# A change to a kernel

A Trainium2 kernel in Tile. Each change is traced through the code before it is run; then its result is given, and at the end why.

## The inputs

From the reference program:

~~~python
D_MODEL = 1024
BATCH = 1
SEQ = 2048
DEPTH = 1
DEC_BATCH = 8
DEC_SEQ = 8
PAST_LEN = 2048
PAGE_SIZE = 128
ATTN_WIDTH = D_MODEL // 2
POOL_WIDTH = D_MODEL - ATTN_WIDTH
HEAD_DIM = 64
N_HEADS = ATTN_WIDTH // HEAD_DIM
N_KV_HEADS = 2
GROUP = N_HEADS // N_KV_HEADS
WINDOW = 128
BLOCK = 128
ROPE_THETA = 10000.0
POOL_WINDOWS = (2, 4, 8, 16)
N_POOL_GROUPS = len(POOL_WINDOWS)
POOL_CG = POOL_WIDTH // N_POOL_GROUPS
POOL_BUF = max(POOL_WINDOWS) - 1
D_FF = 4 * D_MODEL
PLE_DIM = 256
EPS = 1e-6
Q_COLS = N_HEADS * HEAD_DIM
KV_COLS = N_KV_HEADS * HEAD_DIM
IN_COLS = Q_COLS + 2 * KV_COLS + POOL_WIDTH
NEG = -1e30
kernel_name = "hymba_pool_swa_sink_decoder_step"
_drawn_inputs = setup_inputs
def setup_inputs(seed: int = 0) -> dict:
    key = jax.random.key(seed)
    ks = jax.random.split(key, 24)
    f32 = jnp.float32
    nrm = lambda k, s: jax.random.normal(k, s, f32)
    gain = lambda k, n: 1.0 + 0.1 * nrm(k, (DEPTH, n))
    return {
        "x_prompt": nrm(ks[0], (BATCH, SEQ, D_MODEL)),
        "x_sample": nrm(ks[1], (DEC_BATCH, DEC_SEQ, D_MODEL)),
        "state_k": nrm(ks[2], (DEPTH, DEC_BATCH, WINDOW, N_KV_HEADS, HEAD_DIM)),
        "state_v": nrm(ks[3], (DEPTH, DEC_BATCH, WINDOW, N_KV_HEADS, HEAD_DIM)),
        "state_pool": nrm(ks[4], (DEPTH, DEC_BATCH, POOL_BUF, POOL_WIDTH)),
        "p_prompt": nrm(ks[5], (DEPTH, BATCH, SEQ, PLE_DIM)),
        "p_sample": nrm(ks[6], (DEPTH, DEC_BATCH, DEC_SEQ, PLE_DIM)),
        "w_in": nrm(ks[7], (DEPTH, D_MODEL, IN_COLS)) * D_MODEL ** -0.5,
        "attn_sinks": 0.5 * nrm(ks[8], (DEPTH, N_HEADS)),
        "pool_w": nrm(ks[9], (DEPTH, N_POOL_GROUPS, POOL_CG, POOL_CG)) * POOL_CG ** -0.5,
        "pool_scale": gain(ks[10], POOL_WIDTH),
        "g_attn_out": gain(ks[11], ATTN_WIDTH),
        "g_pool_out": gain(ks[12], POOL_WIDTH),
        "w_out": nrm(ks[13], (DEPTH, ATTN_WIDTH + POOL_WIDTH, D_MODEL)) * (ATTN_WIDTH + POOL_WIDTH) ** -0.5,
        "g_pre_mix": gain(ks[14], D_MODEL),
        "g_post_mix": gain(ks[15], D_MODEL),
        "g_pre_mlp": gain(ks[16], D_MODEL),
        "g_post_mlp": gain(ks[17], D_MODEL),
        "w_up": nrm(ks[18], (DEPTH, D_MODEL, D_FF)) * D_MODEL ** -0.5,
        "w_down": nrm(ks[19], (DEPTH, D_FF, D_MODEL)) * D_FF ** -0.5,
        "w_ple": nrm(ks[20], (DEPTH, PLE_DIM, D_MODEL)) * PLE_DIM ** -0.5,
        "w_ple_gate": nrm(ks[21], (DEPTH, D_MODEL, D_MODEL)) * D_MODEL ** -0.5,
        "b_ple_gate": 0.01 * nrm(ks[22], (DEPTH, D_MODEL)),
    }
def setup_inputs(seed=0):
    import zlib
    import numpy as np
    out = dict(_drawn_inputs(seed))
    spreads = {}
    factors = {'attn_sinks': 8.0, 'b_ple_gate': 57.55}
    for name, (base, spread) in spreads.items():
        noise = np.random.default_rng([zlib.crc32(name.encode()), seed]).standard_normal(out[name].shape)
        drawn = base * np.exp(spread * noise) if base else spread * noise
        out[name] = __import__('jax').numpy.asarray(drawn.astype(out[name].dtype))
    for name, factor in factors.items():
        out[name] = (out[name] * factor).astype(out[name].dtype)
    return out
~~~

## The kernel

This version passes the check below. Parts that the changes do not touch are left out, as marked.

~~~python
# ... lines 1 to 4 stand in the diff
from concourse import mybir
from concourse._compat import with_exitstack
F32 = mybir.dt.float32
F32R = mybir.dt.float32r
BF16 = mybir.dt.bfloat16
AF = mybir.ActivationFunctionType
ALU = mybir.AluOpType
PSUM = bass.MemoryType.PSUM
P = 128
D = 1024
SEQ = 2048
NDEC = 8
TDEC = 8
NS = NDEC * TDEC
PAST = 2048
WIN = 128
HD = 64
NH = 8
DFF = 4096
INC = 1280
PLE = 256
EPS = 1e-6
NEG = -1e30
NT = SEQ // P
POOL_W = (2, 4, 8, 16)
HALO = 15
# ... lines 31 to 39 stand in the diff
def constant_table():
    c = np.zeros((P, C_COLS), np.float32)
    p = np.arange(P)[:, None]
    j = np.arange(256)[None, :]
    c[:, C_MASK : C_MASK + 256] = np.where((j > p) & (j <= p + P), 0.0, NEG)
    b4, t = p // 32, p % 8
    for q in range(2):
        o = C_SMASK + q * 192
        js = np.arange(P)[None, :]
        c[:, o : o + P] = np.where(js > t, 0.0, NEG)
        jn = np.arange(NS)[None, :]
        ok = (jn // TDEC == q * 4 + b4) & (jn % TDEC <= t)
        c[:, o + P : o + 192] = np.where(ok, 0.0, NEG)
# ... lines 53 to 65 stand in the diff
    return np.concatenate([cos, cos, -sin, sin], axis=1)
@with_exitstack
def trunk(ctx: ExitStack, tc: tile.TileContext, i: dict, o: dict):
    nc = tc.nc
    V, A, G, T, SY = nc.vector, nc.scalar, nc.gpsimd, nc.tensor, nc.sync
# ... lines 71 to 74 left out
    w_in, w_out, w_up, w_down = (i[n][0] for n in ("w_in", "w_out", "w_up", "w_down"))
    w_ple, w_gate = i["w_ple"][0], i["w_ple_gate"][0]
    yp = o["y_prompt"][0]
    ys = o["y_sample"].rearrange("b t d -> (b t) d")
    def xrows(t):
        return xs if t < 0 else xp[t * P : (t + 1) * P]
# ... lines 81 to 96 stand in the diff
        w = sum(tn(t) for t in ts)
        mixd.append(dp.tile([P, 8, w], F32, name=f"mixd{b}"))
        order = [t for t in ts if t >= 0] + [t for t in ts if t < 0]
        off = 0
        for t in order:
            where[t] = (b, off)
            off += tn(t)
    def lo_of(out, full, hi):
        V.tensor_tensor(out=out, in0=full, in1=hi.bitcast(F32), op=ALU.subtract)
    def mm3(ps, lhs, rhs, first, last):
        T.matmul(ps, lhs[0], rhs[0], start=first, stop=False)
        T.matmul(ps, lhs[0], rhs[1], start=False, stop=False)
        T.matmul(ps, lhs[1], rhs[0], start=False, stop=last)
    def rstd_of(pool, ss, n, dim, cols=1):
        r = pool.tile([P, cols], F32, tag="rst", bufs=6, name="rst")
        G.tensor_scalar(out=r[:n], in0=ss, scalar1=1.0 / dim, scalar2=EPS, op0=ALU.mult, op1=ALU.add)
        q = pool.tile([P, cols], F32, tag="rsq", bufs=6, name="rsq")
# ... lines 114 to 151 stand in the diff
            V.tensor_tensor(out=pr, in0=pr, in1=raw[:, 512:1024].rearrange("p (g d) -> p g d", g=4), op=ALU.mult)
            A.copy(out=pw[:, 0], in_=pr)
            lo_of(pw[:, 1], pr, pw[:, 0])
        vps = []
        for r in range(3):
            vp = ca.tile([P, 2, 2, 192], F32R, name=f"vp{r}")
            G.memset(vp.bitcast(F32), 0.0)
            vps.append(vp)
# ... lines 160 to 189 stand in the diff
                        (wi[k][:, 0, c0 : c0 + cw], wi[k][:, 1, c0 : c0 + cw]),
# ... lines 191 to 262 stand in the diff
                sm = over.pool.tile([P, 4], F32, tag="sm", bufs=2, name="sm")
                for h2 in range(2):
                    sc = scp.tile([P, 2, 256], F32, tag="sc", name="sc")
                    for e in range(2):
# ... lines 267 to 290 left out
                es = over.pool.tile([P, 4], F32, tag="es", bufs=2, name="es")
                V.tensor_tensor(out=es, in0=nm, in1=sinkb[:, g * 4 : g * 4 + 4], op=ALU.add)
                A.activation(out=es, in_=es, func=AF.Exp)
                V.tensor_tensor(out=es, in0=es, in1=sm, op=ALU.add)
# ... lines 295 to 300 stand in the diff
                        T.transpose(ps[:, hh % 2, hh // 2, :], pr[:, hh, kb * P : (kb + 1) * P], ident)
                    pt = over.pool.tile([P, 2, 2, 2 * P], F32R, tag="pt", bufs=3, name="pt")
# ... lines 303 to 308 stand in the diff
                        vs = slice(64 - 64 * e, 192 - 64 * e)
                        mm3(
                            ov,
                            (vp[:, g, 0, vs], vp[:, g, 1, vs]),
                            (pt[:, 0, e], pt[:, 1, e]),
# ... lines 314 to 319 stand in the diff
            n = tn(t)
            nb, w = (NDEC, TDEC) if t < 0 else (1, P)
# ... lines 322 to 330 stand in the diff
                V.tensor_copy(ux[:, :, :, :HALO], ps[:, :, :ns].rearrange("p g (b j) -> p g b j", b=nb))
            elif t == 0:
                V.memset(ux[:, :, :, :HALO], 0.0)
            else:
                V.tensor_copy(ux[:, :, :, :HALO], state["ux"][:, :, :, P : P + HALO])
            ps = tr.tile([P, 4, P], F32, tag="tr", name="tru")
            for g in range(4):
                T.transpose(ps[:, g, :n], u[:n, g * P : (g + 1) * P], ident[:n, :n])
# ... lines 339 to 374 stand in the diff
            A.copy(out=mix[:, 4:8, :n], in_=pq[:, :, :n])
            A.activation(out=sq[:, 4:8, :n], in_=pq[:, :, :n], func=AF.Square)
        def finish(t, mix, sq):
            n = tn(t)
# ... lines 379 to 384 stand in the diff
            ss = pa.tile([P, 2], F32, tag="ss2", bufs=2, name="ss2")
            V.tensor_scalar(out=ss[:n], in0=ps[:n], scalar1=1.0 / 512, scalar2=EPS, op0=ALU.mult, op1=ALU.add)
# ... lines 387 to 406 stand in the diff
            V.tensor_copy(q2[:n], qr[:n].rearrange("p (g h) d -> p h g d", g=2))
            for hh in range(4):
                T.transpose(ps[:, hh * n : (hh + 1) * n], q2[:n, hh].rearrange("p g d -> p (g d)"), ident[:n, :n])
            T.transpose(ps[:, 4 * n : 5 * n], kr[:n].rearrange("p g d -> p (g d)"), ident[:n, :n])
            for hh in range(4):
# ... lines 412 to 417 stand in the diff
                gr = slice(g * 64, g * 64 + 64)
                sc = scp.tile([P, 2, 192], F32, tag="sc", name="scs")
                for q in range(2):
                    for b4 in range(4):
# ... lines 422 to 429 left out
                    T.matmul(
                        sc[:, q, P:],
                        qT[gr, q * 4 : q * 4 + 4].rearrange("p b h t -> p (b h t)"),
                        kn[gr, :],
# ... lines 434 to 439 stand in the diff
                for q in range(2):
                    V.tensor_tensor_reduce(
                        out=pr[:, q],
                        in0=sc[:, q],
                        in1=ct[:, C_SMASK + q * 192 : C_SMASK + (q + 1) * 192],
# ... lines 445 to 450 left out
                    A.activation(out=pr[:, q], in_=pr[:, q], func=AF.Exp, scale=-1.0, bias=nm[:, q : q + 1], accum_out=sm[:, q : q + 1])
                es = sp.tile([P, 2], F32, tag="ess", bufs=2, name="ess")
                A.activation(out=es, in_=nm, func=AF.Exp, bias=ssink[:, g : g + 1])
                V.tensor_tensor(out=es, in0=es, in1=sm, op=ALU.add)
# ... lines 455 to 466 stand in the diff
                for e in range(2):
                    er = slice(e * 64, e * 64 + 64)
                    pv = ptn[:n, g].rearrange("p q (b h e t) -> p e h (q b) t", b=4, h=2, e=2)[:, e]
                    T.matmul(po[er, 2 * g : 2 * g + 2].rearrange("p c b t -> p c (b t)"), vr[:n, gc], pv, start=True, stop=False)
                    for b in range(NDEC):
                        pb = pts[:, g, b // 4].rearrange("p (b h e t) -> p e b h t", b=4, h=2, e=2)[:, e, b % 4]
                        T.matmul(po[er, 2 * g : 2 * g + 2, b, :], sv[:, b, gc], pb, start=False, stop=b == NDEC - 1)
            pf = po.rearrange("p c b t -> p c (b t)")
            A.copy(out=mix[:, 0:4, :n], in_=pf)
# ... lines 476 to 516 stand in the diff
            else:
                for k, g in enumerate(gains):
                    A.mul(out=w[:, 0, k], in_=raw[:, k], mul=g)
                    V.scalar_tensor_tensor(
                        out=w[:, 1, k], in0=raw[:, k], scalar=g, in1=w[:, 0, k].bitcast(F32), op0=ALU.mult, op1=ALU.subtract
# ... lines 522 to 528 stand in the diff
            A.activation(out=junk[:n], in_=src, func=AF.Square, accum_out=ss[:n])
            return rstd_of(pb, ss[:n], n, D)
        def transposed(src, n, dst):
            for j in range(2):
                ps = trb.tile([P, 4, P], F32, tag="tr", name="trx")
                for c in range(4):
                    T.transpose(ps[:, c, :n], src[:n, (4 * j + c) * P : (4 * j + c + 1) * P], ident[:n, :n])
                d, off = dst[j]
                A.copy(out=d[:, 0, :, off : off + n], in_=ps[:, :, :n])
                lo_of(d[:, 1, :, off : off + n], ps[:, :, :n], d[:, 0, :, off : off + n])
        for b, ts in enumerate(BLOCKS):
            order = [t for t in ts if t >= 0] + [t for t in ts if t < 0]
            halves = [order[:3], order[3:]]
            wid = [sum(tn(t) for t in h) for h in halves]
            at = {}
            for h, tl in enumerate(halves):
                off = 0
                for t in tl:
# ... lines 547 to 573 stand in the diff
                    if nh == 0:
                        zs[t] = pb.tile([P, D], F32, tag="z", bufs=6, name="z")
                    pab = [acc.tile([P, 512], F32, tag="acc", name="pab") for _ in range(2)]
                    for cg in range(2):
# ... lines 578 to 591 left out
                    if nh == 1:
# ... lines 593 to 595 left out
                        rs = sumsq(z[:n], n)
                        V.scalar_tensor_tensor(out=z[:n], in0=z[:n], scalar=rs[:n], in1=bc["g_post_mix"][:n], op0=ALU.mult, op1=ALU.mult)
                        V.tensor_tensor(out=xt[:n], in0=xt[:n], in1=z[:n], op=ALU.add)
                        G.dma_start(x1d[:n, order.index(t)], xt[:n])
                        rs = sumsq(xt[:n], n)
                        hx = z
                        V.scalar_tensor_tensor(out=hx[:n], in0=xt[:n], scalar=rs[:n], in1=bc["g_pre_mlp"][:n], op0=ALU.mult, op1=ALU.mult)
                        for cg in range(2):
                            if hf[h][cg] is None:
                                hf[h][cg] = act_tile(wid[h])
                        transposed(hx, n, [(hf[h][0], off), (hf[h][1], off)])
# ... lines 607 to 625 stand in the diff
                    h, off = at[t]
                    if g == 0:
                        zs[t] = pb.tile([P, D], F32, tag="z", bufs=6, name="z")
                    for nh in range(2):
                        ns = slice(nh * 512, nh * 512 + 512)
                        ps = acc.tile([P, 512], F32, tag="acc", name="dn")
# ... lines 632 to 645 left out
            for t in order:
                n = tn(t)
                h, off = at[t]
# ... lines 649 to 651 left out
                rs = sumsq(z[:n], n)
                V.scalar_tensor_tensor(out=z[:n], in0=z[:n], scalar=rs[:n], in1=bc["g_post_mlp"][:n], op0=ALU.mult, op1=ALU.mult)
# ... lines 654 to 660 left out
                pt = pb.tile([P, PLE], F32, tag="pt", bufs=2, name="pt")
                SY.dma_start(pt[:n], psm if t < 0 else pp[t * P : (t + 1) * P])
                ps = trb.tile([P, 2, P], F32, tag="tr", name="trp")
# ... lines 664 to 667 left out
            for nh in range(2):
                ns = slice(nh * 512, nh * 512 + 512)
                wg = [wunit([2, 512], w_gate[u * 256 : (u + 1) * 256, ns].rearrange("(k p) f -> p k f", p=P)) for u in range(4)]
                wp = wunit([2, 512], w_ple[:, ns].rearrange("(k p) f -> p k f", p=P))
                for t in order:
                    n = tn(t)
                    h, off = at[t]
                    pg = acc.tile([P, 512], F32, tag="acc", name="pg")
# ... lines 676 to 685 left out
                    pl = acc.tile([P, 512], F32, tag="acc", name="pl")
# ... lines 687 to 695 left out
                    V.tensor_tensor(out=y[:n], in0=pg[:n], in1=bc["b_ple_gate"][:n, ns], op=ALU.add)
# ... lines 697 to 716 left out
def kernel(**inputs):
# ... lines 718 to 723 left out
    arrays, ins, outs = {}, {}, {}
    for n, a in given.items():
        arrays[f"in_{n}_dram"] = a
# ... lines 727 to 733 stand in the diff
~~~

## The check

Each version is built for the chip and then run in the instruction-level simulator with its race detector on. The run must end, and the outputs must be finite and agree with the reference within bounds. A version can fail by a data race, a semaphore race, a deadlock, NaN or inf, wrong values, a read of memory that it has not written, or a refusal by the build. The simulator fills memory that was never written with NaN and refuses most reads of bytes that still belong to an earlier tile. Tile gives a tile its slot at its first write; tiles of one tag take their slots in the order in which the code first writes them, while other ready work may be reordered; a deadlock over slots is found when the kernel is built. The race detector takes semaphore waits and drains, with what follows from them, as order. Queue order serves between TensorE's matmuls and transposes, except in the row-tile case below; on another engine it does not order a compute instruction's write after an earlier compute instruction's read, whatever the distance. It also counts as data races, when nothing orders them, two engines on one PSUM bank and 32-partition quadrant, reads included; two matmuls from different row tiles of one tiling mode into one bank and quadrant; and two Pool instructions in which different Q7 cores both read or both write the same 16 partitions, the cores being counted from each operand's start partition. A wait on an engine's compute instruction covers its earlier compute instructions. Most reads of SBUF or PSUM bytes last written under another tensor's name are refused, padding included.

## Change 1, to the kernel above

~~~diff
--- before.py
+++ after.py
@@ -1,4 +1,5 @@
 from contextlib import ExitStack
+from itertools import zip_longest
 import numpy as np
 import concourse.bass as bass
 import concourse.tile as tile
@@ -31,9 +32,10 @@
 C_MASK = 0
 C_SMASK = 256
 C_ICNT = C_SMASK + 2 * 192
-C_ONE = C_ICNT + 64
-C_HOT = C_ONE + 2
+C_HOT = C_ICNT + 64
 C_COLS = C_HOT + 4
+ORDER = "f f a f p f f p a a f f f f l l f f f a f p a f f f f p f a"
+ORDER0 = "a f p a a p a f f p a f f a f f f a f a"
 BLOCKS = [[-1, 0, 1, 2, 3, 4], [5, 6, 7, 8, 9], [10, 11, 12, 13, 14, 15]]
 def tn(t):
     return NS if t < 0 else P
@@ -53,13 +55,11 @@
     for g, w in enumerate(POOL_W):
         cnt = np.minimum(np.arange(16) + 1, w).astype(np.float32)
         c[:, C_ICNT + g * 16 : C_ICNT + (g + 1) * 16] = np.float32(1.0) / cnt
-    c[:, C_ONE] = 1.0
-    c[:, C_ONE + 1] = -0.5
     c[np.arange(P), C_HOT + (np.arange(P) // TDEC) % 4] = 1.0
     return c
 def rope_table():
     half = HD // 2
-    inv = (np.float32(10000.0) ** (-np.arange(half, dtype=np.float32) / np.float32(half))).astype(np.float32)
+    inv = (10000.0 ** (-np.arange(half) / half)).astype(np.float32)
     pos = np.concatenate([np.arange(SEQ), np.tile(PAST + np.arange(TDEC), NDEC)]).astype(np.float32)
     ang = (pos[:, None] * inv[None, :]).astype(np.float32)
     cos, sin = np.cos(ang).astype(np.float32), np.sin(ang).astype(np.float32)
@@ -81,16 +81,18 @@
     cp = ctx.enter_context(tc.tile_pool(name="cp", bufs=1))
     dp = ctx.enter_context(tc.tile_pool(name="dp", bufs=1, space=bass.MemoryType.DRAM))
     ct = cp.tile([P, C_COLS], F32, name="ct")
-    SY.dma_start(ct, i["consts"])
     ident = cp.tile([P, P], F32, name="ident")
     G.memset(ident, 0.0)
     G.affine_select(out=ident, in_=ident, compare_op=ALU.not_equal, fill=1.0, base=0, pattern=[[-1, P]], channel_multiplier=1)
     identr = cp.tile([P, P], F32R, name="identr")
     V.tensor_copy(identr, ident)
     rap = cp.tile([P, NT + 1, 2], F32, name="rap")
-    gout = cp.tile([P, 8], F32, name="gout")
-    ones = ct[:, C_ONE : C_ONE + 1]
-    mhalf = ct[:, C_ONE + 1 : C_ONE + 2]
+    gains = cp.tile([P, 16], F32, name="gains")
+    gpre, gout = gains[:, 0:8], gains[:, 8:16]
+    small = cp.tile([P, 8], F32, name="small")
+    ones, mhalf = small[:, 0:1], small[:, 1:2]
+    G.memset(ones, 1.0)
+    G.memset(mhalf, -0.5)
     mixd = []
     where = {}
     for b, ts in enumerate(BLOCKS):
@@ -114,38 +116,46 @@
         G.tensor_tensor(out=q[:n], in0=r[:n], in1=mhalf[:n].to_broadcast([n, cols]) if cols > 1 else mhalf[:n], op=ALU.pow)
         return q
     with ExitStack() as sa:
+        wp = sa.enter_context(tc.tile_pool(name="wp", bufs=1))
+        fp = sa.enter_context(tc.tile_pool(name="fp", bufs=2))
         ca = sa.enter_context(tc.tile_pool(name="ca", bufs=1))
         pa = sa.enter_context(tc.tile_pool(name="pa", bufs=2))
-        tr = sa.enter_context(tc.tile_pool(name="tr", bufs=2, space=PSUM))
         mmp = sa.enter_context(tc.tile_pool(name="mmp", bufs=2, space=PSUM))
         scp = sa.enter_context(tc.tile_pool(name="scp", bufs=2, space=PSUM))
+        tr = sa.enter_context(tc.tile_pool(name="tr", bufs=2, space=PSUM))
         op = sa.enter_context(tc.tile_pool(name="op", bufs=2, space=PSUM))
-        gpre = ca.tile([P, D], F32, name="gpre")
-        SY.dma_start(gpre, i["g_pre_mix"].to_broadcast([P, D]))
+        graw = pa.tile([16, P], F32, tag="u", bufs=2, name="graw", padded_shape=[16, 512])
+        SY.dma_start(graw[0:8], i["g_pre_mix"][0].rearrange("(k p) -> k p", p=P))
+        SY.dma_start(graw[8:12], i["g_attn_out"][0].rearrange("(k p) -> k p", p=P))
+        SY.dma_start(graw[12:16], i["g_pool_out"][0].rearrange("(k p) -> k p", p=P))
+        gps = tr.tile([P, 16], F32, tag="tr", name="gps", padded_shape=[P, 512])
+        T.transpose(gps, graw, ident[:16, :16])
+        V.tensor_copy(gains, gps)
         sinkb = ca.tile([P, NH], F32, name="sinkb")
-        SY.dma_start(sinkb, i["attn_sinks"].to_broadcast([P, NH]))
         nsink = ca.tile([P, NH], F32, name="nsink")
-        V.tensor_scalar_mul(nsink, sinkb, -1.0)
-        hot = ca.tile([P, 2, 4], F32, name="hot")
-        V.tensor_tensor(
-            out=hot,
-            in0=sinkb.rearrange("p (g h) -> p g h", g=2),
-            in1=ct[:, C_HOT : C_HOT + 4].unsqueeze(1).to_broadcast([P, 2, 4]),
-            op=ALU.mult,
-        )
-        ssink = ca.tile([P, 2], F32, name="ssink")
-        V.tensor_reduce(out=ssink, in_=hot, axis=mybir.AxisListType.X, op=ALU.add)
-        nssink = ca.tile([P, 2], F32, name="nssink")
-        V.tensor_scalar_mul(nssink, ssink, -1.0)
-        wi = [ca.tile([P, 2, INC], F32R, name=f"wi{k}") for k in range(8)]
+        ssink, nssink = small[:, 2:4], small[:, 4:6]
+        def load_sinks():
+            SY.dma_start(sinkb, i["attn_sinks"].to_broadcast([P, NH]))
+            V.tensor_scalar_mul(nsink, sinkb, -1.0)
+            hot = pa.tile([P, 2, 4], F32, tag="u", bufs=2, name="hot", padded_shape=[P, 2, 256])
+            V.tensor_tensor(
+                out=hot,
+                in0=sinkb.rearrange("p (g h) -> p g h", g=2),
+                in1=ct[:, C_HOT : C_HOT + 4].unsqueeze(1).to_broadcast([P, 2, 4]),
+                op=ALU.mult,
+            )
+            V.tensor_reduce(out=ssink, in_=hot, axis=mybir.AxisListType.X, op=ALU.add)
+            V.tensor_scalar_mul(nssink, ssink, -1.0)
+        wi = [wp.tile([P, 2, INC], F32R, name=f"wi{k}") for k in range(8)]
         pw = ca.tile([P, 2, 4, P], F32R, name="pw")
         def load_w_in(k):
-            raw = over.pool.tile([P, INC], F32, tag="raw", bufs=2, name="raw")
+            raw = over.pool.tile([P, INC], F32, tag="raw", bufs=4, name="raw")
             SY.dma_start(raw, w_in[k * P : (k + 1) * P, :])
-            A.copy(out=wi[k][:, 0], in_=raw)
-            lo_of(wi[k][:, 1], raw, wi[k][:, 0])
+            g = gpre[:, k : k + 1]
+            A.mul(out=wi[k][:, 0], in_=raw, mul=g)
+            V.scalar_tensor_tensor(out=wi[k][:, 1], in0=raw, scalar=g, in1=wi[k][:, 0].bitcast(F32), op0=ALU.mult, op1=ALU.subtract)
         def load_pool_w():
-            raw = over.pool.tile([P, INC], F32, tag="raw", bufs=2, name="raw")
+            raw = over.pool.tile([P, INC], F32, tag="raw", bufs=4, name="raw")
             pr = raw[:, 0:512].rearrange("p (g d) -> p g d", g=4)
             SY.dma_start(pr, i["pool_w"][0].rearrange("g c d -> c g d"))
             SY.dma_start(raw[:, 512:1024], i["pool_scale"].to_broadcast([P, 512]))
@@ -160,30 +170,35 @@
         state = {"kp": None, "ux": None}
         class over:
             pool = None
-        def front(t):
+        def head(t):
             n = tn(t)
-            x = pa.tile([P, D], F32, tag="x", bufs=2, name="x")
+            x = fp.tile([P, D], F32, tag="x", bufs=2, name="x")
             SY.dma_start(x[:n], xrows(t))
-            cs = pa.tile([P, 128], F32, tag="cs", bufs=2, name="cs")
+            cs = fp.tile([P, 128], F32, tag="cs", bufs=2, name="cs")
             r0 = SEQ if t < 0 else t * P
             SY.dma_start(cs[:n], i["rope"][r0 : r0 + n])
-            junk = pa.tile([P, D], BF16, tag="junk", bufs=1, name="junk")
+            junk = fp.tile([P, D], BF16, tag="rb", bufs=2, name="junk")
             ss = pa.tile([P, 1], F32, tag="ss", bufs=3, name="ss")
             A.activation(out=junk[:n], in_=x[:n], func=AF.Square, accum_out=ss[:n])
             rs = rstd_of(pa, ss[:n], n, D)
-            V.scalar_tensor_tensor(out=x[:n], in0=x[:n], scalar=rs[:n], in1=gpre[:n], op0=ALU.mult, op1=ALU.mult)
+            V.tensor_scalar_mul(cs[:n], cs[:n], rs[:n])
+            return x, cs, rs
+        def front(t, x, cs, rs, res):
+            n = tn(t)
             hTs = []
             for j in range(2):
-                hT = pa.tile([P, 2, 4, P], F32R, tag="hT", bufs=3, name="hT")
+                hT = fp.tile([P, 2, 4, P], F32R, tag="hT", bufs=4, name="hT")
                 hTs.append(hT)
                 ps = tr.tile([P, 4, P], F32, tag="tr", name="trh")
                 for c in range(4):
                     T.transpose(ps[:, c, :n], x[:n, (j * 4 + c) * P : (j * 4 + c + 1) * P], ident[:n, :n])
                 A.copy(out=hT[:, 0, :, :n], in_=ps[:, :, :n])
                 lo_of(hT[:, 1, :, :n], ps[:, :, :n], hT[:, 0, :, :n])
-            def gemm(c0, cw, name):
-                ps = mmp.tile([P, 512], F32, tag="mm", name=name)
+                yield
+            def gemm(c0, cw, ps, step=2):
                 for k in range(8):
+                    if k and k % step == 0:
+                        yield
                     mm3(
                         ps[:n, :cw],
                         (hTs[k // 4][:, 0, k % 4, :n], hTs[k // 4][:, 1, k % 4, :n]),
@@ -191,72 +206,93 @@
                         k == 0,
                         k == 7,
                     )
-                return ps
             def rope(ps, h, out):
                 s = ps.rearrange("p (h d) -> p h d", h=h)
-                b = pa.tile([P, 8, HD], F32, tag="rb", bufs=2, name="rb")[:n, :h]
+                b = fp.tile([P, 8, HD], F32, tag="rb", bufs=2, name="rb")[:n, :h]
                 cc = cs[:n, 0:64].unsqueeze(1).to_broadcast([n, h, 64])
                 V.tensor_tensor(out=out, in0=s, in1=cc, op=ALU.mult)
                 for u in range(2):
                     sn = cs[:n, 64 + u * 32 : 96 + u * 32].unsqueeze(1).to_broadcast([n, h, 32])
                     V.tensor_tensor(out=b[:, :, u * 32 : u * 32 + 32], in0=s[:, :, (1 - u) * 32 : (1 - u) * 32 + 32], in1=sn, op=ALU.mult)
                 G.tensor_tensor(out=out, in0=out, in1=b, op=ALU.add)
-            kvps = gemm(512, 256, "kvps")
-            kr = pa.tile([P, 2, HD], F32, tag="kr", bufs=2, name="kr")
+            kvps = mmp.tile([P, 512], F32, tag="mm", name="kvps")
+            if t < 0:
+                qps = mmp.tile([P, 512], F32, tag="mm", name="qps")
+                ups = op.tile([P, 512], F32, tag="o", name="ups")
+                for _ in zip_longest(gemm(512, 256, kvps, 1), gemm(0, 512, qps, 1), gemm(768, 512, ups, 1)):
+                    pass
+            else:
+                yield from gemm(512, 256, kvps)
+            kr = fp.tile([P, 2, HD], F32, tag="kr", bufs=2, name="kr")
             rope(kvps[:n, 0:128], 2, kr[:n])
             vr = None
             if t < 0 or t == NT - 1:
-                vr = pa.tile([P, 128], F32, tag="vr", bufs=1, name="vr")
-                A.copy(out=vr[:n], in_=kvps[:n, 128:256])
+                vr = fp.tile([P, 128], F32, tag="vr", bufs=1, name="vr")
+                A.mul(out=vr[:n], in_=kvps[:n, 128:256], mul=rs[:n])
             if t >= 0:
                 vp = vps[t % 3]
                 vv = kvps[:, 128:256].rearrange("p (g d) -> p g d", g=2)
-                A.copy(out=vp[:, :, 0, 64:128], in_=vv)
-                lo_of(vp[:, :, 1, 64:128], vv, vp[:, :, 0, 64:128])
-            qps = gemm(0, 512, "qps")
-            qr = pa.tile([P, NH, HD], F32, tag="qr", bufs=2, name="qr")
+                A.mul(out=vp[:, :, 0, 64:128], in_=vv, mul=rs)
+                V.scalar_tensor_tensor(
+                    out=vp[:, :, 1, 64:128], in0=vv, scalar=rs, in1=vp[:, :, 0, 64:128].bitcast(F32), op0=ALU.mult, op1=ALU.subtract
+                )
+            yield
+            if t >= 0:
+                qps = mmp.tile([P, 512], F32, tag="mm", name="qps")
+                yield from gemm(0, 512, qps)
+            qr = fp.tile([P, NH, HD], F32, tag="qr", bufs=2, name="qr")
             rope(qps[:n, :512], NH, qr[:n])
-            ups = gemm(768, 512, "ups")
+            kp = qT = None
+            if t >= 0:
+                khl = over.pool.tile([P, 2, 4, HD], F32R, tag="khl", bufs=1, name="khl")
+                kb = kr.unsqueeze(2).to_broadcast([P, 2, 2, HD])
+                V.tensor_copy(khl[:, :, 0:2, :], kb)
+                lo_of(khl[:, :, 2:4, :], kb, khl[:, :, 0:2, :])
+                qhl = over.pool.tile([P, NH, 2, HD], F32R, tag="qhl", bufs=1, name="qhl")
+                V.tensor_copy(qhl[:, :, 0, :], qr)
+                lo_of(qhl[:, :, 1, :], qr, qhl[:, :, 0, :])
+            yield
+            if t >= 0:
+                ups = mmp.tile([P, 512], F32, tag="mm", name="ups")
+            for j, _ in enumerate(gemm(768, 512, ups) if t >= 0 else ()):
+                yield
+                if j == 0:
+                    kp = over.pool.tile([P, 4, 256], F32R, tag="kp", bufs=2, name="kp")
+                    ps = tr.tile([P, 4, P], F32R, tag="tr", name="trk")
+                    for g in range(2):
+                        for e in range(2):
+                            T.transpose(ps[:, g * 2 + e, :], khl[:, g, 2 * e : 2 * e + 2, :].rearrange("p a d -> p (a d)"), identr)
+                    A.copy(out=kp[:, :, P:], in_=ps.bitcast(F32))
+                    if t > 0:
+                        V.tensor_copy(kp[:, :, :P], state["kp"][:, :, P:].bitcast(F32))
+                    state["kp"] = kp
+                    yield
+                if j == 2:
+                    qT = over.pool.tile([P, NH, P], F32R, tag="qT", bufs=1, name="qT")
+                    for j in range(2):
+                        ps = tr.tile([P, 4, P], F32R, tag="tr", name="trq")
+                        for c in range(4):
+                            T.transpose(ps[:, c, :], qhl[:, 4 * j + c].rearrange("p a d -> p (a d)"), identr)
+                        A.copy(out=qT[:, 4 * j : 4 * j + 4, :], in_=ps.bitcast(F32))
+                    yield
             u = pa.tile([P, 512], F32, tag="u", bufs=2, name="u")
-            A.copy(out=u[:n], in_=ups[:n])
+            A.mul(out=u[:n], in_=ups[:n], mul=rs[:n])
             if t == NT - 1:
-                G.dma_start(o["new_k_prompt"][0, 0], kr)
-                G.dma_start(o["new_v_prompt"][0, 0], vr.rearrange("p (g d) -> p g d", g=2))
-                G.dma_start(o["new_pool_prompt"][0, 0], u[P - HALO : P])
+                SY.dma_start(o["new_k_prompt"][0, 0], kr)
+                SY.dma_start(o["new_v_prompt"][0, 0], vr.rearrange("p (g d) -> p g d", g=2))
+                SY.dma_start(o["new_pool_prompt"][0, 0], u[P - HALO : P])
             if t < 0:
                 for b in range(NDEC):
                     rows = slice(b * TDEC, (b + 1) * TDEC)
-                    G.dma_start(o["new_k_sample"][0, b, WIN - TDEC :], kr[rows])
-                    G.dma_start(o["new_v_sample"][0, b, WIN - TDEC :], vr[rows].rearrange("p (g d) -> p g d", g=2))
-                    G.dma_start(o["new_pool_sample"][0, b, HALO - TDEC :], u[rows])
-            return kr, vr, qr, u
-        def attention(t, kr, qr, mix, sq):
+                    SY.dma_start(o["new_k_sample"][0, b, WIN - TDEC :], kr[rows])
+                    SY.dma_start(o["new_v_sample"][0, b, WIN - TDEC :], vr[rows].rearrange("p (g d) -> p g d", g=2))
+                    SY.dma_start(o["new_pool_sample"][0, b, HALO - TDEC :], u[rows])
+            res.extend([kr, vr, qr, u, kp, qT])
+        def attention(t, kp, qT, mix, sq):
             nk = 1 if t == 0 else 2
-            khl = over.pool.tile([P, 2, 4, HD], F32R, tag="khl", bufs=1, name="khl")
-            kb = kr.unsqueeze(2).to_broadcast([P, 2, 2, HD])
-            V.tensor_copy(khl[:, :, 0:2, :], kb)
-            lo_of(khl[:, :, 2:4, :], kb, khl[:, :, 0:2, :])
-            kp = over.pool.tile([P, 4, 256], F32R, tag="kp", bufs=2, name="kp")
-            ps = tr.tile([P, 4, P], F32R, tag="tr", name="trk")
-            for g in range(2):
-                for e in range(2):
-                    T.transpose(ps[:, g * 2 + e, :], khl[:, g, 2 * e : 2 * e + 2, :].rearrange("p a d -> p (a d)"), identr)
-            A.copy(out=kp[:, :, P:], in_=ps.bitcast(F32))
-            if t > 0:
-                V.tensor_copy(kp[:, :, :P], state["kp"][:, :, P:].bitcast(F32))
-            state["kp"] = kp
-            qhl = over.pool.tile([P, NH, 2, HD], F32R, tag="qhl", bufs=1, name="qhl")
-            V.tensor_copy(qhl[:, :, 0, :], qr)
-            lo_of(qhl[:, :, 1, :], qr, qhl[:, :, 0, :])
-            qT = over.pool.tile([P, NH, P], F32R, tag="qT", bufs=1, name="qT")
-            for j in range(2):
-                ps = tr.tile([P, 4, P], F32R, tag="tr", name="trq")
-                for c in range(4):
-                    T.transpose(ps[:, c, :], qhl[:, 4 * j + c].rearrange("p a d -> p (a d)"), identr)
-                A.copy(out=qT[:, 4 * j : 4 * j + 4, :], in_=ps.bitcast(F32))
             k0 = 256 - nk * P
             nkey = nk * P
-            po = op.tile([P, 4, P], F32, tag="o", name="po")
+            prs = []
             for g in range(2):
                 pr = over.pool.tile([P, 4, 256], F32, tag="pr", bufs=2, name="pr")
                 nm = over.pool.tile([P, 4], F32, tag="nm", bufs=2, name="nm")
@@ -295,6 +331,12 @@
                 V.reciprocal(es, es)
                 for hh in range(4):
                     V.tensor_scalar_mul(pr[:, hh, :nkey], pr[:, hh, :nkey], es[:, hh : hh + 1])
+                prs.append(pr)
+                yield
+            po = op.tile([P, 4, P], F32, tag="o", name="po")
+            for g in range(2):
+                pr = prs[g]
+                pts = []
                 for kb in range(nk):
                     ps = tr.tile([P, 2, 2, P], F32, tag="tr", name="trp")
                     for hh in range(4):
@@ -303,6 +345,10 @@
                     pv = ps.rearrange("p a b q -> p a (b q)")
                     A.copy(out=pt[:, 0], in_=pv)
                     lo_of(pt[:, 1], pv, pt[:, 0])
+                    pts.append(pt)
+                yield
+                for kb in range(nk):
+                    pt = pts[kb]
                     vp = vps[(t - nk + 1 + kb) % 3]
                     ov = po[:, 2 * g : 2 * g + 2, :].rearrange("p c q -> p (c q)")
                     for e in range(2):
@@ -314,6 +360,8 @@
                             kb == 0 and e == 0,
                             kb == nk - 1 and e == 1,
                         )
+                if g == 0:
+                    yield
             A.copy(out=mix[:, 0:4, :], in_=po)
             A.activation(out=sq[:, 0:4, :], in_=po, func=AF.Square)
         def pooling(t, u, mix, sq):
@@ -322,9 +370,8 @@
             L = HALO + w
             ux = pa.tile([P, 4, nb, L], F32, tag="ux", bufs=2, name="ux", padded_shape=[P, 4, nb, 184 // nb])
             if t < 0:
-                sp = over.pool.tile([P, 512], F32, tag="sp", bufs=1, name="sp")
+                sp = past[2]
                 ns = NDEC * HALO
-                SY.dma_start(sp[:ns], i["state_pool"][0].rearrange("b j c -> (b j) c"))
                 ps = tr.tile([P, 4, P], F32, tag="tr", name="trs")
                 for g in range(4):
                     T.transpose(ps[:, g, :ns], sp[:ns, g * P : (g + 1) * P], ident[:ns, :ns])
@@ -339,36 +386,38 @@
             A.copy(out=ux[:, :, :, HALO:], in_=ps[:, :, :n].rearrange("p g (b w) -> p g b w", b=nb))
             if t >= 0:
                 state["ux"] = ux
-            s = None
+            us = pa.tile([P, 2, 4, nb, L], F32, tag="us", bufs=1, name="us", padded_shape=[P, 2, 4, nb, 184 // nb])
+            def m(ap, gs, a, b):
+                v = ap[:, gs, :, a:b]
+                return v.rearrange("p g b l -> p (g b) l") if nb > 1 else v[:, :, 0, :]
+            for lev in range(4):
+                d = 1 << lev
+                src = ux if lev == 0 else us[:, (lev - 1) % 2]
+                gs = slice(lev, 4)
+                lo = 2 * d - 1
+                G.tensor_tensor(
+                    out=m(us[:, lev % 2], gs, lo, L), in0=m(src, gs, lo, L), in1=m(src, gs, lo - d, L - d), op=ALU.add
+                )
+            yield
             r = pa.tile([P, 4, P], F32, tag="r", bufs=1, name="r")
             for lev in range(4):
-                d = 1 << lev
-                src = ux if lev == 0 else s
-                gs = slice(lev, 4)
-                lo = 2 * d - 1
-                s2 = pa.tile([P, 4, nb, L], F32, tag="us", bufs=2, name="us", padded_shape=[P, 4, nb, 184 // nb])
-                def m(ap, a, b):
-                    v = ap[:, gs, :, a:b]
-                    return v.rearrange("p g b l -> p (g b) l") if nb > 1 else v[:, :, 0, :]
-                G.tensor_tensor(out=m(s2, lo, L), in0=m(src, lo, L), in1=m(src, lo - d, L - d), op=ALU.add)
-                s = s2
-                rv = r[:, lev, :n].rearrange("p (b w) -> p b w", b=nb)
+                s = us[:, lev % 2, lev]
                 V.scalar_tensor_tensor(
-                    out=rv,
-                    in0=s[:, lev, :, HALO:],
-                    scalar=1.0 / (2 * d),
+                    out=r[:, lev, :n].rearrange("p (b w) -> p b w", b=nb),
+                    in0=s[:, :, HALO:],
+                    scalar=1.0 / (2 << lev),
                     in1=ux[:, lev, :, HALO:],
                     op0=ALU.mult,
                     op1=ALU.subtract,
                 )
                 if t == 0:
-                    e = s[:, lev, 0, HALO : HALO + 16]
                     ic = ct[:, C_ICNT + lev * 16 : C_ICNT + (lev + 1) * 16]
-                    V.tensor_tensor(out=r[:, lev, :16], in0=e, in1=ic, op=ALU.mult)
+                    V.tensor_tensor(out=r[:, lev, :16], in0=s[:, 0, HALO : HALO + 16], in1=ic, op=ALU.mult)
                     V.tensor_tensor(out=r[:, lev, :16], in0=r[:, lev, :16], in1=ux[:, lev, 0, HALO : HALO + 16], op=ALU.subtract)
             rr = pa.tile([P, 2, 4, P], F32R, tag="rr", bufs=1, name="rr")
             V.tensor_copy(rr[:, 0, :, :n], r[:, :, :n])
             lo_of(rr[:, 1, :, :n], r[:, :, :n], rr[:, 0, :, :n])
+            yield
             pq = op.tile([P, 4, P], F32, tag="o", name="pq")
             for g in range(4):
                 mm3(pq[:, g, :n], (pw[:, 0, g], pw[:, 1, g]), (rr[:, 0, g, :n], rr[:, 1, g, :n]), True, True)
@@ -379,6 +428,7 @@
             s4 = sq.rearrange("p (h c) q -> p h c q", h=2)
             G.tensor_tensor(out=s4[:, :, 0:2, :n], in0=s4[:, :, 0:2, :n], in1=s4[:, :, 2:4, :n], op=ALU.add)
             G.tensor_tensor(out=s4[:, :, 0, :n], in0=s4[:, :, 0, :n], in1=s4[:, :, 1, :n], op=ALU.add)
+            yield
             ps = op.tile([P, 2], F32, tag="o", name="pss")
             for h in range(2):
                 T.matmul(ps[:n, h : h + 1], s4[:, h, 0, :n], ones, start=True, stop=True)
@@ -387,20 +437,31 @@
             for h in range(2):
                 G.tensor_tensor(out=rap[:n, t + 1, h : h + 1], in0=ss[:n, h : h + 1], in1=mhalf[:n], op=ALU.pow)
             b, off = where[t]
-            G.dma_start(mixd[b][:, :, off : off + n], mix[:, :, :n])
+            SY.dma_start(mixd[b][:, :, off : off + n], mix[:, :, :n])
+        def load_past():
+            sp = over.pool
+            sks = []
+            for j in range(2):
+                sk = sp.tile([P, 4, P], F32, tag="sk", bufs=2, name="sk")
+                SY.dma_start(sk, i["state_k"][0, 4 * j : 4 * j + 4].rearrange("b s g d -> s b (g d)"))
+                sks.append(sk)
+            su = sp.tile([P, 512], F32, name="su")
+            SY.dma_start(su[: NDEC * HALO], i["state_pool"][0].rearrange("b j c -> (b j) c"))
+            sv = sp.tile([P, NDEC, P], F32, tag="raw", bufs=4, name="sv", padded_shape=[P, NDEC, 160])
+            SY.dma_start(sv, i["state_v"][0].rearrange("b s g d -> s b (g d)"))
+            return sv, sks, su
         def sample_attention(kr, vr, qr, mix, sq):
             n = NS
             sp = over.pool
-            sv = sp.tile([P, NDEC, P], F32, name="sv")
-            SY.dma_start(sv, i["state_v"][0].rearrange("b s g d -> s b (g d)"))
-            kT = sp.tile([P, NDEC, P], F32, name="kT")
+            sv, sks, _ = past
+            kT = sp.tile([P, NDEC, P], F32, tag="raw", bufs=4, name="kT", padded_shape=[P, NDEC, 160])
             for j in range(2):
-                sk = sp.tile([P, 4, P], F32, tag="sk", bufs=2, name="sk")
-                SY.dma_start(sk, i["state_k"][0, 4 * j : 4 * j + 4].rearrange("b s g d -> s b (g d)"))
+                sk = sks[j]
                 ps = tr.tile([P, 4, P], F32, tag="tr", name="trk")
                 for c in range(4):
                     T.transpose(ps[:, c, :], sk[:, c, :], ident)
                 V.tensor_copy(kT[:, 4 * j : 4 * j + 4, :], ps)
+                yield
             qT = sp.tile([P, NDEC, 4, TDEC], F32, name="qTs")
             ps = tr.tile([P, 512], F32, tag="tr", name="trq")
             q2 = sp.tile([P, 4, 2, HD], F32, name="q2")
@@ -412,6 +473,7 @@
                 V.tensor_copy(qT[:, :, hh, :], ps[:, hh * n : (hh + 1) * n].rearrange("p (b t) -> p b t", b=NDEC))
             kn = sp.tile([P, n], F32, name="kn")
             V.tensor_copy(kn, ps[:, 4 * n : 5 * n])
+            yield
             pts = sp.tile([P, 2, 2, P], F32, name="pts")
             ptn = sp.tile([P, 2, 2, P], F32, name="ptn")
             for g in range(2):
@@ -434,6 +496,7 @@
                         start=True,
                         stop=True,
                     )
+                yield
                 pr = sp.tile([P, 2, 192], F32, tag="prs", bufs=2, name="prs")
                 nm = sp.tile([P, 2], F32, tag="nms", bufs=2, name="nms")
                 sm = sp.tile([P, 2], F32, tag="sms", bufs=2, name="sms")
@@ -455,12 +518,14 @@
                 V.reciprocal(es, es)
                 for q in range(2):
                     V.tensor_scalar_mul(pr[:, q], pr[:, q], es[:, q : q + 1])
+                yield
                 pt = tr.tile([P, 2, 2, P], F32, tag="tr", name="trps")
                 for q in range(2):
                     T.transpose(pt[:, 0, q], pr[:, q, :P], ident)
                     T.transpose(pt[:n, 1, q], pr[:, q, P:], ident)
                 V.tensor_copy(pts[:, g], pt[:, 0])
                 V.tensor_copy(ptn[:n, g], pt[:n, 1])
+            yield
             po = op.tile([P, 4, NDEC, TDEC], F32, tag="o", name="pos")
             for g in range(2):
                 gc = slice(g * 64, g * 64 + 64)
@@ -476,41 +541,67 @@
             A.activation(out=sq[:, 0:4, :n], in_=pf, func=AF.Square)
         over_s = tc.tile_pool(name="over_s", bufs=1, reuse_waits="tile")
         over.pool = over_s.__enter__()
+        def run(*gens):
+            for g in gens:
+                for _ in g:
+                    pass
+        def weave(order, **gens):
+            for c in order.split():
+                next(gens[c], None)
+            run(*(g for c, g in gens.items() if c != "p"))
+        heads = {-1: head(-1)}
         for k in range(8):
             load_w_in(k)
+        heads[0] = head(0)
+        past = load_past()
+        SY.dma_start(ct, i["consts"])
+        load_sinks()
+        res = {t: [] for t in range(-1, NT)}
+        run(front(-1, *heads[-1], res[-1]))
         load_pool_w()
-        for c in range(2):
-            SY.dma_start(gout[:, 4 * c : 4 * c + 4], i["g_attn_out" if c == 0 else "g_pool_out"][0].rearrange("(c p) -> p c", p=P))
-        G.dma_start(o["new_k_sample"][0, :, : WIN - TDEC], i["state_k"][0, :, TDEC:])
-        G.dma_start(o["new_v_sample"][0, :, : WIN - TDEC], i["state_v"][0, :, TDEC:])
-        G.dma_start(o["new_pool_sample"][0, :, : HALO - TDEC], i["state_pool"][0, :, TDEC:])
-        for t in [-1] + list(range(NT)):
-            kr, vr, qr, u = front(t)
+        def tail(t, u, mix, sq):
+            yield from pooling(t, u, mix, sq)
+            yield
+            yield from finish(t, mix, sq)
+        last = iter(())
+        for t in range(-1, NT):
+            kr, vr, qr, u, kp, qT = res[t]
             mix = pa.tile([P, 8, P], F32, tag="mix", bufs=2, name="mix")
-            sq = pa.tile([P, 8, P], F32, tag="sq", bufs=1, name="sq")
+            sq = pa.tile([P, 8, P], F32, tag="sq", bufs=2, name="sq")
+            if t + 2 < NT:
+                heads[t + 2] = head(t + 2)
+            f = front(t + 1, *heads[t + 1], res[t + 1]) if t + 1 < NT else iter(())
+            p = tail(t, u, mix, sq)
             if t < 0:
-                sample_attention(kr, vr, qr, mix, sq)
-            else:
-                attention(t, kr, qr, mix, sq)
-            pooling(t, u, mix, sq)
-            finish(t, mix, sq)
-            if t < 0:
+                a = sample_attention(kr, vr, qr, mix, sq)
+                for c in ORDER0.split():
+                    next({"a": a, "p": p, "f": f}[c], None)
+                run(a, p)
                 over_s.__exit__(None, None, None)
                 over.pool = sa.enter_context(tc.tile_pool(name="over_p", bufs=1, reuse_waits="tile"))
+                run(f)
+            else:
+                weave(ORDER, a=attention(t, kp, qT, mix, sq), p=p, f=f, l=last)
+                last = p
+        run(last)
+        SY.dma_start(o["new_k_sample"][0, :, : WIN - TDEC], i["state_k"][0, :, TDEC:])
+        SY.dma_start(o["new_v_sample"][0, :, : WIN - TDEC], i["state_v"][0, :, TDEC:])
+        SY.dma_start(o["new_pool_sample"][0, :, : HALO - TDEC], i["state_pool"][0, :, TDEC:])
     with ExitStack() as sb:
-        cb = sb.enter_context(tc.tile_pool(name="cb", bufs=1))
-        pb = sb.enter_context(tc.tile_pool(name="pb", bufs=2))
-        trb = sb.enter_context(tc.tile_pool(name="trb", bufs=2, space=PSUM))
-        upp = sb.enter_context(tc.tile_pool(name="upp", bufs=2, space=PSUM))
-        acc = sb.enter_context(tc.tile_pool(name="acc", bufs=4, space=PSUM))
+        def pool(name, bufs=1, **k):
+            return sb.enter_context(tc.tile_pool(name=name, bufs=bufs, reuse_waits="tile", **k))
+        rawp, actp, wup, pb, cb = pool("rawp"), pool("actp"), pool("wup"), pool("pb"), pool("cb")
+        acc = pool("acc", 4, space=PSUM)
+        trb = pool("trb", 2, space=PSUM)
+        upp = pool("upp", 2, space=PSUM)
         bc = {}
-        for name in ("g_post_mix", "g_pre_mlp", "g_post_mlp", "b_ple_gate"):
+        def rows_of(name):
             bc[name] = cb.tile([P, D], F32, name=name)
             SY.dma_start(bc[name], i[name].to_broadcast([P, D]))
         def wunit(shape, load, gains=None):
-            raw = pb.tile([P, *shape], F32, tag="raw", bufs=3, name="raw")
+            raw = rawp.tile([P, *shape], F32, tag="raw", bufs=3, name="raw")
             SY.dma_start(raw, load)
-            w = pb.tile([P, 2, *shape], F32R, tag="w", bufs=6, name="w")
+            w = wup.tile([P, 2, *shape], F32R, tag="w", bufs=6, name="w")
             if gains is None:
                 A.copy(out=w[:, 0], in_=raw)
                 lo_of(w[:, 1], raw, w[:, 0])
@@ -522,7 +613,7 @@
                     )
             return w
         def act_tile(hw):
-            return pb.tile([P, 2, 4, hw], F32R, tag="act", bufs=6, name="act", padded_shape=[P, 2, 4, 384])
+            return actp.tile([P, 2, 4, hw], F32R, tag="act", bufs=6, name="act", padded_shape=[P, 2, 4, 384])
         def sumsq(src, n):
             junk = pb.tile([P, D], BF16, tag="junk", bufs=1, name="junk")
             ss = pb.tile([P, 1], F32, tag="ss", bufs=3, name="ss")
@@ -547,27 +638,35 @@
                     at[t] = (h, off)
                     off += tn(t)
             mx = [[None, None], [None, None]]
-            for h in range(2):
-                for cg in range(2):
-                    mx[h][cg] = act_tile(wid[h])
-                    for c in range(0, 4, 2):
-                        raw = pb.tile([P, 2, wid[h]], F32, tag="raw", bufs=3, name="rawm", padded_shape=[P, 2, 512])
-                        o0 = 0 if h == 0 else wid[0]
-                        SY.dma_start(raw, mixd[b][:, cg * 4 + c : cg * 4 + c + 2, o0 : o0 + wid[h]])
-                        A.copy(out=mx[h][cg][:, 0, c : c + 2], in_=raw)
-                        lo_of(mx[h][cg][:, 1, c : c + 2], raw, mx[h][cg][:, 0, c : c + 2])
+            def load_mix(h, cg):
+                mx[h][cg] = act_tile(wid[h])
+                for c in range(0, 4, 2):
+                    raw = rawp.tile([P, 2, wid[h]], F32, tag="raw", bufs=3, name="rawm", padded_shape=[P, 2, 512])
+                    o0 = 0 if h == 0 else wid[0]
+                    SY.dma_start(raw, mixd[b][:, cg * 4 + c : cg * 4 + c + 2, o0 : o0 + wid[h]])
+                    A.copy(out=mx[h][cg][:, 0, c : c + 2], in_=raw)
+                    lo_of(mx[h][cg][:, 1, c : c + 2], raw, mx[h][cg][:, 0, c : c + 2])
             zs, hf = {}, [[None, None], [None, None]]
             x1d = dp.tile([P, len(order), D], F32, name=f"x1d{b}")
             for nh in range(2):
                 ns = slice(nh * 512, nh * 512 + 512)
-                wu = [
-                    wunit(
-                        [2, 512],
-                        w_out[u * 256 : (u + 1) * 256, ns].rearrange("(k p) f -> p k f", p=P),
-                        [gout[:, 2 * u + k : 2 * u + k + 1] for k in range(2)],
+                wu = []
+                for u in range(4):
+                    if nh == 0 and u % 2 == 0:
+                        load_mix(0, u // 2)
+                    wu.append(
+                        wunit(
+                            [2, 512],
+                            w_out[u * 256 : (u + 1) * 256, ns].rearrange("(k p) f -> p k f", p=P),
+                            [gout[:, 2 * u + k : 2 * u + k + 1] for k in range(2)],
+                        )
                     )
-                    for u in range(4)
-                ]
+                if nh == 0:
+                    load_mix(1, 0)
+                    load_mix(1, 1)
+                    if b == 0:
+                        for name in ("g_post_mix", "g_pre_mlp", "g_post_mlp", "b_ple_gate"):
+                            rows_of(name)
                 for t in order:
                     n = tn(t)
                     h, off = at[t]
@@ -607,19 +706,29 @@
             zs = {}
             for g in range(DFF // 512):
                 ff = [act_tile(wid[h]) for h in range(2)]
-                for c in range(4):
+                def up(c, w, h):
+                    ps = upp.tile([P, 512], F32, tag="up", name="up")
+                    for k in range(8):
+                        a = hf[h][k // 4]
+                        mm3(ps[:, : wid[h]], (w[:, 0, k], w[:, 1, k]), (a[:, 0, k % 4], a[:, 1, k % 4]), k == 0, k == 7)
+                    r = pb.tile([P, 384], F32, tag="relu", bufs=2, name="relu")[:, : wid[h]]
+                    A.activation(out=r, in_=ps[:, : wid[h]], func=AF.Relu)
+                    A.activation(out=r, in_=r, func=AF.Square)
+                    V.tensor_copy(ff[h][:, 0, c], r)
+                    lo_of(ff[h][:, 1, c], r, ff[h][:, 0, c])
+                def up_w(c):
                     f0 = (g * 4 + c) * P
-                    w = wunit([8, P], w_up[:, f0 : f0 + P].rearrange("(k p) f -> p k f", p=P))
+                    return wunit([8, P], w_up[:, f0 : f0 + P].rearrange("(k p) f -> p k f", p=P))
+                if g == 0:
+                    ws = [up_w(c) for c in range(4)]
                     for h in range(2):
-                        ps = upp.tile([P, 512], F32, tag="up", name="up")
-                        for k in range(8):
-                            a = hf[h][k // 4]
-                            mm3(ps[:, : wid[h]], (w[:, 0, k], w[:, 1, k]), (a[:, 0, k % 4], a[:, 1, k % 4]), k == 0, k == 7)
-                        r = pb.tile([P, 384], F32, tag="relu", bufs=2, name="relu")[:, : wid[h]]
-                        A.activation(out=r, in_=ps[:, : wid[h]], func=AF.Relu)
-                        A.activation(out=r, in_=r, func=AF.Square)
-                        V.tensor_copy(ff[h][:, 0, c], r)
-                        lo_of(ff[h][:, 1, c], r, ff[h][:, 0, c])
+                        for c in range(4):
+                            up(c, ws[c], h)
+                else:
+                    for c in range(4):
+                        w = up_w(c)
+                        for h in range(2):
+                            up(c, w, h)
                 wd = [wunit([D], w_down[(g * 4 + c) * P : (g * 4 + c + 1) * P, :]) for c in range(4)]
                 for t in order:
                     n = tn(t)
@@ -727,7 +836,7 @@
         ins[n] = nc.dram_tensor(f"in_{n}_dram", a.shape, mybir.dt.from_np(a.dtype), kind="ExternalInput").ap()
     for n, s in _OUTS:
         outs[n] = nc.dram_tensor(f"out_{n}_dram", s, F32, kind="ExternalOutput").ap()
-    with tile.TileContext(nc) as tc:
+    with tile.TileContext(nc, schedule_with_timeline_sim=True) as tc:
         trunk(tc, ins, outs)
     r = run_bass_kernel_spmd(nc, [arrays], core_ids=[0])
     return tuple(r.results[0][f"out_{n}_dram"] for n, _ in _OUTS)
~~~

### Trace

1. Diff in order.
- Constants: `C_ONE` goes, `C_HOT` moves to 704, `ORDER` and `ORDER0` are added; the rope table's `inv` is now float64, then cast.
- `gains` [P,16] and `small` [P,8] replace `gout` and the constant columns.
- New pools are `wp` and `fp`; `graw` and `hot` share tag "u", and `gps` shares PSUM tag "tr".
- `w_in` is scaled by `gpre`; `raw` goes to 4 buffers.
- `front` is split into `head` and a generator, and khl/kp/qhl/qT move into it; junk moves to tag "rb", and hT has 4 buffers.
- `attention`, `pooling`, `finish` and `sample_attention` become generators; `us` is one tile and `sq` has 2 buffers.
- `load_past` is new; DMAs move to SY.
- The driver weaves generators by token strings.
- Phase two gets new pools, `load_mix`, and a different `up` order. The TileContext takes a scheduling flag.

2. Gains. Rows 0–7, 8–11 and 12–15 of `graw` are written by three DMAs. `T.transpose(gps, graw, ident[:16, :16])` gives [128,16], and `gpre` and `gout` are its halves. Every byte read is written. `ones` and `mhalf` get their `G.memset` before use, and `small[:, 2:6]` is written in `load_sinks` before sample attention reads it. Closed.

3. Is the deferred rstd complete? `head` multiplies `cs` by `rs`, so rope scales q and k. V is scaled by `A.mul(... mul=rs)` and its residual by `scalar=rs`, and u by `mul=rs[:n]`. The gain sits in `wi`. All three column groups get rstd exactly once.

4. SBUF in phase one is tight, so bytes are summed per partition with 32-byte rounding.
- cp: 2848+512+512+160+64+32 = 4128.
- wp: 8·10240 = 81920.
- fp: 8192+1024+4096+16384+1024+512+4096 = 35328.
- ca: 32+32+4096+9216 = 13376.
- pa: u 4096, ss/rst/rsq 480, ux 5888, us 5888, r 2048, rr 4096, mix 8192, sq 8192, ss2 64 = 38944.
- over_p: sm/nm/es 192, pr 8192, khl 2048, kp 8192, qhl 4096, qT 4096, pt 12288 = 39104.

The total is 212800. The Trainium skill's SBUF page gives 224 KiB less 16 KiB, 212992 bytes. It fits, though barely, as far as the printed tiles show; lines 267–290 are left out.

5. PSUM in phase one: mmp, scp, tr and op at 2 banks each make 8. In `front(-1)`, kvps and qps take both "mm" slots and ups takes an "o" slot, so the three interleaved groups sit in three banks and no `start` clears another's bits (the skill's PSUM page: the zero region is one bank). Closed.

6. Does `front(0)` allocate in the pool that is about to close? `ORDER0` holds 9 f tokens. The yields of `front(0)` are: hT 2, kv gemm 3 (k=2,4,6), one after vp, q gemm 3. The ninth next stops at k=6 of the q gemm, before `khl = over.pool.tile`. `run(a, p)` precedes `over_s.__exit__`, and `run(f)` follows the new `over_p`. The count is exact.

7. Slots. `x` and `cs` have 2 buffers: `head(t+2)` needs the slot of tile t, whose front was finished one iteration earlier. vp: `front(t+1)` writes `vps[(t+1)%3]` while attention(t) reads t-1 and t, which are distinct. qT has one buffer: attention reads it in its first two steps (tokens 3 and 9), while `front(t+1)` writes it only after the j==2 yield of the u gemm, well past 9 f steps; token 9 comes after 5. The raw tag: eight weights, sv, pool raw, kT over 4 slots, with only sv held long. No cycle.

8. Does the woven order keep producers ahead of consumers on `sq`? Tile takes dependencies from program order, so the emission order decides. Steps of `attention`: a1 is g=0 softmax, a2 g=1 softmax, a3 the pt tiles for g=0, a4 their matmuls (`if g == 0: yield`), a5 the pt tiles for g=1, a6 the last matmuls and then `A.activation(out=sq[:, 0:4, :], in_=po, func=AF.Square)`. So `sq[:, 0:4]` is written only in a6.

Steps of `tail`: p1 runs to the yield after the `us` loop; p2 to the yield after `rr`; p3 does pq and writes `sq[:, 4:8]`, then stops at the bare `yield`; p4 enters `finish`, emits both G additions, and stops at its yield.

9. Tokens of `ORDER`, numbered: f1 f2 a3 f4 p5 f6 f7 p8 a9 a10 f11 f12 f13 f14 l15 l16 f17 f18 f19 a20 f21 p22 a23 f24 f25 f26 f27 p28 f29 a30. The p tokens are 5, 8, 22, 28; the a tokens are 3, 9, 10, 20, 23, 30. The fourth p is token 28; the sixth a is token 30. Thus `G.tensor_tensor(out=s4[:, :, 0:2, :n], in0=s4[:, :, 0:2, :n], in1=s4[:, :, 2:4, :n])` is emitted before any write of `sq[:, 0:4]` in that tile. Its h=0 half covers chunks 0–3, exactly attention's part.

Could a hidden yield in `pooling` save it? Its lines are all printed and hold two yields. `finish` has none before the additions. `ORDER0` has only 3 p tokens and `run(a, p)` finishes a first, so t=-1 is correct; the fault begins at t=0.

10. What does the read find? `sq` has 2 slots. t=-1 takes the first and t=0 the second, whose `[:, 0:4]` nothing has ever written: the simulator holds NaN there. At t=1 the first slot still holds sq(-1) bytes in that half. If neither read stopped the run, a6 would later overwrite chunk 0, and `T.matmul(ps..., s4[:, h, 0, :n], ones)` would sum one chunk of four: finite but wrong attention norms.

11. Remaining places. Phase two: acc 4, trb 2, upp 2 make 8 banks, and the tiles are those of before in separate pools. `up` with g==0 holds 4 w slots of 6. `load_mix` writes each `mx` half before the token loop. No further fault stands out.

12. Ranking: the read of `sq[:, 0:4]` in `finish` at t=0 comes before its writer on every schedule, since the emission order itself is reversed. It is met before any wrong output; a NaN report is the near alternative, wrong values the later consequence. Forecast: the run should fail on a read of never-written memory.

Verdict before the run: it reads memory that it has not written, or goes out of bounds (chance of passing: 4 in 100).

### Result

The version read memory that it had not written, or went out of bounds.

~~~text
RuntimeError: Attempt to read data for sbuf tensor sq_669 (id: 100) accessed memory that's partially uninitialized
~~~

## Trying a fix

Step 9 found this: the message's `sq_669` is the `sq` of t=0, whose attention half the additions of `finish` read at token 28, before token 30 writes it. Dropping that fourth p leaves them to token l15 of the next tile, where the two l tokens complete `tail`.

~~~diff
--- before.py
+++ after.py
@@ -35,5 +35,5 @@
 C_HOT = C_ICNT + 64
 C_COLS = C_HOT + 4
-ORDER = "f f a f p f f p a a f f f f l l f f f a f p a f f f f p f a"
+ORDER = "f f a f p f f p a a f f f f l l f f f a f p a f f f f f a"
 ORDER0 = "a f p a a p a f f p a f f a f f f a f a"
 BLOCKS = [[-1, 0, 1, 2, 3, 4], [5, 6, 7, 8, 9], [10, 11, 12, 13, 14, 15]]
~~~

With three p tokens, `tail` halts at its bare yield, `weave` finishes attention, and the next tile's two l tokens, or `run(last)` for the final tile, emit the additions and the rest. `sq` has two slots, so tile t's remains valid while tile t+1 writes the other. Tile sizes and PSUM demand stay the same. The remaining risk is a second fault hidden by the early stop, such as a race or wrong values in phase two or in a left-out line. Chance of passing: 88 in 100.

The patched version passed the check.

The run confirms that three p tokens let the build and every comparison pass; the patched version was not run on a chip. The patch cures the fault: both halves of `sq` are emitted before the additions. It gives up only the fourth p, so the additions move to the next tile's weave, or `run(last)`. Exchanging tokens 28 and 30 would by the code also order them (not run).

## Why change 1 failed

The deciding rule is in the code: `weave` emits instructions in token order, and Tile takes a tile's dependencies from that order, so a read emitted before its writer gets no wait for it. Before the change, plain calls of `attention`, `pooling` and `finish`, in that order, kept every write of a tile's `sq` ahead of the additions. A chip would be harmed by the code itself: the late square overwrites chunk 0, so the ones-matmul would sum one attention chunk of four (not run).

The trace in hindsight. Steps 8–10 decided it, and their counts of yields and tokens hold on a recount. The space total of 212800 bytes and the nine f steps before `over_s.__exit__` recount correctly too. The patched version keeps the pools, `ORDER0`, the PSUM layout and phase two, so its pass settles those doubts for the check. Step 7's claim about which attention steps read qT rests on left-out lines; step 4 flagged the same gap in its total. Step 10's wrong norms after an unstopped read are not run.

To carry over. When stages become generators woven by a token string, count each generator's yields and check that every write which a read needs is emitted before that read, here both halves of `sq` before the additions of `finish`.
